# A change to a kernel

A Trainium2 kernel in raw Bass. Each change is traced through the code before it is run; then its result is given, and at the end why.

## The inputs

From the reference program:

~~~python
D_MODEL = 2048
BATCH = 1
SEQ = 256
DEPTH = 2
N_META = 16
N_A = DEPTH // 2
N_B = DEPTH - N_A
HG_KDIM = 128
HG_HEADS = D_MODEL // HG_KDIM
HG_FDIM = HG_HEADS * HG_KDIM
HG_VDIM = D_MODEL // HG_HEADS
CHUNK = 64
FOX_HEADS = 16
FOX_HDIM = D_MODEL // FOX_HEADS
Q_BLOCK = 128
EPS = 1e-6
MASK_VALUE = -1e30
DEPTH_2 = 1
HYENA_WIDTH = 1024
HYENA_ORDER = 2
HYENA_EMB = 33
HYENA_FILTER_HIDDEN = 64
HYENA_FAST_DECAY = 0.3
HYENA_SLOW_DECAY = 1.5
HYENA_TARGET = 1e-2
MLSTM_WIDTH = 1024
MLSTM_HEADS = 4
MLSTM_HEAD_DIM = MLSTM_WIDTH // MLSTM_HEADS
MLSTM_CHUNK = 128
N_MLSTM_GATES = 4 * MLSTM_HEADS
SHORT_CONV = 3
SHORT_CONV_CH = 3 * HYENA_WIDTH + 2 * MLSTM_WIDTH
IN_COLS = SHORT_CONV_CH + 2 * MLSTM_WIDTH + N_MLSTM_GATES + 2 * D_MODEL
FFN_HIDDEN = -(-8 * D_MODEL // (3 * 256)) * 256
RMS_EPS = 1e-6
_drawn_inputs = setup_inputs
def setup_inputs(seed=0):
    out = dict(first_inputs(seed))
    for name, value in second_inputs(seed + 1).items():
        if name != "x":
            out[name + "_2"] = value
    return out
def setup_inputs(seed=0):
    import zlib
    import numpy as np
    out = dict(_drawn_inputs(seed))
    spreads = {}
    factors = {'gamma_lb': 6.844,
     'a_norm': 3.129,
     'a_out_norm': 4.174,
     'kv_norm': 8.0,
     'fox_b_f': 4.451,
     'fox_k_norm': 8.0,
     'b_norm': 8.0,
     'b_q_norm': 8.0,
     'filt_freq1_2': 30.072,
     'filt_freq2_2': 30.968,
     'norm1_w_2': 8.0,
     'w_in_2': 3.483,
     'conv_w_2': 3.466,
     'conv_b_2': 64.0,
     'filt_w1_2': 3.624,
     'filt_b1_2': 4.386,
     'filt_w2_2': 3.616,
     'filt_b2_2': 8.0,
     'filt_w3_2': 3.584,
     'hyena_bias_2': 5.976,
     'mlstm_gate_bias_2': 64.0,
     'w_branch_a_2': 3.52,
     'w_branch_b_2': 64.0,
     'w_out_2': 3.473,
     'norm2_w_2': 64.0,
     'w_gate_up_2': 33.992,
     'w_down_2': 34.008}
    for name, (base, spread) in spreads.items():
        noise = np.random.default_rng([zlib.crc32(name.encode()), seed]).standard_normal(out[name].shape)
        drawn = base * np.exp(spread * noise) if base else spread * noise
        out[name] = jnp.asarray(drawn.astype(out[name].dtype))
    for name, factor in factors.items():
        out[name] = (out[name] * factor).astype(out[name].dtype)
    return out
~~~

## The kernel

This version passes the check below. Parts that the changes do not touch are left out, as marked.

~~~python
from contextlib import ExitStack
import numpy as np
import concourse.bass as bass
from concourse import mybir
F32 = mybir.dt.float32
F32R = mybir.dt.float32r
U32 = mybir.dt.uint32
ALU = mybir.AluOpType
ACT = mybir.ActivationFunctionType
X = mybir.AxisListType.X
P = 128
D = 2048
NT = D // P
META, SEQ = 16, 256
T = META + SEQ
HEADS = 16
HW = 1024
HT = HW // P
MH = 4
FFN = 5632
FT = FFN // P
# ... lines 22 to 25 left out
RING = 4
CHUNK = 1024
GROUP = 4
# ... lines 29 to 39 left out
TWO_PI_C = float(np.float32(2 * np.pi - TWO_PI_A - TWO_PI_B))
ROUND = 1.5 * 2 ** 23
PI_BELOW = 3.1415925
# ... lines 43 to 53 stand in the diff
        return self.c0 + gg * self.k_chunks + c
    def slot(self, gg, c):
        return self.first(gg, c) % RING
    def index(self, p, gg, c):
        return p * (2 * self.k_chunks) + self.first(gg, c)
    def landings(self, p, gg, c):
        return p * (2 * self.k_chunks // RING) + (self.first(gg, c) // RING + 1)
class Mini:
    def __init__(self, tok0, tokens):
        self.c0, self.tok0, self.tokens = Product.chunks, tok0, tokens
        self.use0 = list(Product.uses)
# ... lines 65 to 85 stand in the diff
    n_chunks = Product.chunks
    assert n_chunks % RING == 0 and tuple(stream.shape) == (n_chunks, P, CHUNK)
    pieces = {"a_in": 4, "a_out": 4, "kv": 4, "b_in": 4, "b_out": HEADS, "w2": 4, "branches": 4, "out2": 4,
# ... lines 89 to 91 left out
    for name, n in pieces.items():
        piece0[name], total = total, total + n
        x_split[name] = total
    with ExitStack() as ctx:
        sems = {}
        def S(name):
            if name not in sems:
                sems[name] = ctx.enter_context(nc.semaphore(name))
            return sems[name]
        def sb(stack, name, shape, dt=F32):
            return stack.enter_context(nc.sbuf_tensor(name, shape, dt))
        raw = [sb(ctx, f"raw{i}", [P, CHUNK]) for i in range(RING)]
        hi = [sb(ctx, f"hi{i}", [P, CHUNK], F32R) for i in range(RING)]
        lo = [sb(ctx, f"lo{i}", [P, CHUNK], F32R) for i in range(RING)]
# ... lines 106 to 108 left out
        small = sb(ctx, "small", [P, 2, T])
# ... lines 110 to 114 left out
        PS = ctx.enter_context(nc.psum_tensor("PS", [P, 8, 512], F32))
# ... lines 116 to 134 left out
        with ExitStack() as ph:
            y_win = sb(ph, "y_win", [P, 2, 2, 512])
            y_FB = sb(ph, "y_FB", [P, 2, 2, 512])
            y_SUM = sb(ph, "y_SUM", [P, 2, 512])
            y_K = sb(ph, "y_K", [P, 2, 2, 512])
            y_U = sb(ph, "y_U", [P, 2, 512])
# ... lines 141 to 148 stand in the diff
            AV = sb(ph, "AV", [P, NT, T])
            AZ = sb(ph, "AZ", [P, NT, T])
            AB = sb(ph, "AB", [P, NT, T])
            a_m = sb(ph, "a_m", [P, 2, T])
            gam = sb(ph, "gam", [P, 7, NT])
# ... lines 154 to 158 left out
        with ExitStack() as ph:
            BK = sb(ph, "BK", [P, NT, T])
            BV = sb(ph, "BV", [P, NT, T])
            BQ = sb(ph, "BQ", [P, NT, SEQ])
            BZ = sb(ph, "BZ", [P, NT, SEQ])
# ... lines 164 to 180 left out
        with ExitStack() as ph:
            MG = sb(ph, "MG", [P, 2 * NT, SEQ])
            HY = sb(ph, "HY", [P, 3 * HT, SEQ])
            MO = sb(ph, "MO", [P, HT, SEQ])
            with ExitStack() as sub:
                MV = sb(sub, "MV", [P, HT, SEQ])
                QK = sb(sub, "QK", [P, 2 * HT, SEQ])
                ml_m = sb(sub, "ml_m", [P, 2, 2, SEQ])
                dftm = sb(sub, "dftm", [P, 4, 2, SEQ])
                m_C = sb(sub, "m_C", [P, 16])
            with ExitStack() as sub:
                w3_0 = sb(sub, "w3_0", [FILT, 4, 512])
# ... lines 193 to 203 stand in the diff
        for name in ("a_in", "a_out", "kv", "b_in", "w2", "out2", "gate_up"):
            prod[name].x_ready = piece0[name]
        prod["br_b"].x_ready = piece0["branches"]
        prod["br_a"].x_ready = piece0["branches"] + 2
        prod["b_in"].full_rms = True
        sums_after = [prod["a_in"], prod["kv"], prod["w2"], prod["gate_up"], prod["down"]]
# ... lines 210 to 212 left out
        hi_ready, lo_ready, chunk_used = S("hi_ready"), S("lo_ready"), S("chunk_used")
        bank_free = [S("bank_free0"), S("bank_free1")]
        def group_done(eng, q, p, gg):
# ... lines 216 to 221 stand in the diff
                    if then is before and c in early:
                        early[c]()
# ... lines 224 to 244 stand in the diff
            def weights(slot, chunk_at):
                sp.dma_start(raw[slot][:, :].unsqueeze(1), stream.rearrange("c p n -> p c n")[:, chunk_at, :])\
                    .then_inc(landed[slot], 16)
# ... lines 248 to 258 left out
            for q in range(4):
                sp.wait_ge(S("result_ready"), q + 1)
                sp.dma_start(out[:, 4 * q:4 * q + 4, :], H[:, 4 * q:4 * q + 4, META:]).then_inc(S("stored"), 16)
            sp.wait_ge(S("stored"), 64)
        @block.gpsimd
        def _(gp):
# ... lines 265 to 268 left out
            def fold_squares(i, scratch, n):
                for half in range(2):
                    gp.wait_ge(S("squares"), 4 * i + 2 * half + 2)
# ... lines 272 to 276 left out
                gp.tensor_tensor(t, t, scratch[:, 8:12, 0:n], ALU.add).then_inc(S("squares_adding"), 1)
                gp.wait_ge(S("squares_adding"), 3 * i + 3)
                t = scratch[:, 0:2, 0:n]
                gp.tensor_tensor(t, t, scratch[:, 2:4, 0:n], ALU.add).then_inc(S("squares_folded"), 1)
# ... lines 281 to 304 left out
        def _(act):
# ... lines 306 to 312 left out
            def chunk(q, p, gg, c):
# ... lines 314 to 316 left out
                act.activation(hi[s][:, :], raw[s][:, :], ACT.Copy).then_inc(hi_ready, 1)
            def mini(m):
                for c in range(2):
                    k = m.c0 + c
                    act.wait_ge(landed[k % RING], 16 * (k // RING + 1))
                    act.wait_ge(chunk_used, k + 1)
# ... lines 323 to 331 stand in the diff
            def squares(q, scratch, tok0, n):
                act.activation(scratch[:, 4 * q:4 * q + 4, 0:n], H[:, 4 * q:4 * q + 4, tok0:tok0 + n],
                               ACT.Square).then_inc(S("squares"), 1)
            def scaled_input(name, i, scratch, tok0, n):
                act.wait_ge(chunk_used, prod[name].c0 + RING)
                for q in range(4):
                    act.wait_ge(S("xg_ready"), 16 * i[0] + 4 * q + 4)
                    act.activation(XH[:, 4 * q:4 * q + 4, 0:n], scratch[:, 4 * q:4 * q + 4, 0:n], ACT.Copy)\
# ... lines 340 to 352 left out
            def a_piece(k):
                def do():
                    act.wait_ge(S("xg_ready"), 4 * k + 4)
                    act.activation(XH[:, 4 * k:4 * k + 4, :], AB[:, 4 * k:4 * k + 4, :], ACT.Copy).then_inc(S("xh_ready"), 1)
# ... lines 357 to 373 left out
            def with_log(after, quarter):
                def both(p, gg):
                    after(p, gg)
                    if gg == 0:
                        act.wait_ge(S("a_forget"), 4 * quarter + 4)
                        act.activation(AB[:, 4 * quarter:4 * quarter + 4, :], AF[:, 4 * quarter:4 * quarter + 4, :],
                                       ACT.Ln).then_inc(S("a_log"), 1)
                return both
            tail = follow(act, q, chunk, lambda: None,
                          [(2, fs[0]), (2, fs[1])] + [(1, with_log(fs[2 + i // 2], i)) for i in range(4)], a_mid,
                          early=a_early)
# ... lines 385 to 391 left out
            def a_mix():
# ... lines 393 to 396 left out
                for i in range(HEADS + 2):
                    if i + 1 < HEADS:
                        a_exps(i + 1)
                    if i < HEADS:
# ... lines 401 to 404 left out
                        act.activation(a_VT[s][:, 0:256], PS[:, s, 128:384], ACT.Copy).then_inc(S("a_v"), 1)
                        act.activation(a_VT[s][0:16, 256:384], PS[0:16, s, 0:128], ACT.Copy).then_inc(S("a_v"), 1)
                    if i >= 2:
# ... lines 408 to 412 left out
                        act.activation(AQ[:, h, :], PS[:, 7, 0:T], ACT.Copy).then_inc(S("a_oe"), 1)
# ... lines 414 to 416 left out
                for g in range(4):
                    act.wait_ge(S("a_gated"), g + 1)
                    act.activation(XH[:, 4 * g:4 * g + 4, :], AQ[:, 4 * g:4 * g + 4, :], ACT.Copy)\
                        .then_inc(S("xh_ready"), 1)
            follow(act, prod["a_out"], chunk, a_mix, [(2, nothing)])
            follow(act, prod["kv"], chunk, lambda: scaled_input("kv", (1, 1), AB, 0, T), [(4, nothing)],
                   lambda: rms(1, T))
            mini(prod["fl"])
            def b_mid():
                act.wait_ge(S("f_abs"), 1)
                own(act.activation(F_row[:, 2, :], F_row[:, 1, :], ACT.Exp, scale=-1.0))
# ... lines 428 to 434 stand in the diff
                    if h >= 2:
                        act.wait_ge(S("b_sum"), h - 1)
                    act.activation(b_SQ[h % 2][:, 0:T], BK[:, h, :], ACT.Square).then_inc(S("b_sq"), 1)
                    act.activation(b_SQ[h % 2][:, T:T + SEQ], BQ[:, h, :], ACT.Square).then_inc(S("b_sq"), 1)
# ... lines 439 to 443 left out
                for i in range(HEADS + 2):
                    if i < HEADS:
# ... lines 446 to 449 left out
                        act.activation(b_VT[s][:, 0:256], PS[:, 4, 128:384], ACT.Copy).then_inc(S("b_v"), 1)
                        act.activation(b_VT[s][0:16, 256:384], PS[0:16, 4, 0:128], ACT.Copy).then_inc(S("b_v"), 1)
# ... lines 452 to 456 left out
                    if 1 <= i <= HEADS:
# ... lines 458 to 461 left out
                        act.activation(b_PT[h % 2][:, 0:256], PS[:, 6, 0:256], ACT.Copy).then_inc(S("b_pta"), 1)
                    if i >= 2:
                        h = i - 2
                        act.wait_ge(S("b_y"), h + 1)
# ... lines 466 to 477 stand in the diff
                act.wait_ge(S("m_gates_scaled"), 1)
                for d in range(2):
                    for k in range(2):
                        r = 32 * (2 * d + k)
                        act.activation(MR[:, d, k, :], small[r:r + MH, 0, 0:SEQ], ACT.Identity,
# ... lines 483 to 493 left out
                act.activation(m_C[:, :], PS[:, 2, 0:16], ACT.Copy).then_inc(S("m_c"), 1)
# ... lines 495 to 511 left out
                def turned(u):
                    act.wait_ge(S("y_ut"), u + 1)
                    act.activation(y_U[:, :, :], PS[:, 2:4, :], ACT.Copy).then_inc(S("y_u"), 1)
# ... lines 515 to 525 left out
                    turned(u)
                for k in range(4):
                    src = (MO if k < 2 else HY)[:, 4 * (k % 2):4 * (k % 2) + 4, :]
# ... lines 529 to 561 stand in the diff
        def _(dve):
            n_self = [0]
            def own(ins, name=None, count=None):
                if name is None:
# ... lines 566 to 574 left out
            def chunk(q, p, gg, c):
# ... lines 576 to 580 left out
            def mini(m):
                for c in range(2):
# ... lines 583 to 585 left out
                    dve.tensor_tensor(lo[k % RING][:, :], raw[k % RING][:, :], hi[k % RING][:, :].bitcast(F32),
                                      ALU.subtract).then_inc(lo_ready, 1)
            def nothing(p, gg):
# ... lines 589 to 600 stand in the diff
                        .then_inc(S("xg_ready"), 1)
            def residual(q, gain, scratch, tok0, n):
# ... lines 603 to 608 stand in the diff
                        gained(2 * p + gg, gain, scratch, tok0, n)
                return after
            def scaled_input(name, gain, scratch, tok0, n, missing):
                for k in range(4 - missing, 3):
                    gained(k, gain, scratch, tok0, n)
# ... lines 614 to 618 left out
            def lo_piece(name, k, src, n):
                dve.wait_ge(S("xh_ready"), piece0[name] + k + 1)
                dve.tensor_tensor(XL[:, 4 * k:4 * k + 4, 0:n], src, XH[:, 4 * k:4 * k + 4, 0:n].bitcast(F32),
                                  ALU.subtract).then_inc(S("xl_ready"), 1)
# ... lines 623 to 644 left out
            def a_piece(k):
                def do():
                    dve.wait_ge(S(f"h_landed{k}"), 16)
                    gained(k, "a_norm", AB, 0, T)
                    lo_piece("a_in", k, AB[:, 4 * k:4 * k + 4, :], T)
# ... lines 650 to 652 left out
            def a_mid():
# ... lines 654 to 657 left out
                dve.tensor_tensor(gam[:, 1, :], g0, gam[:, 0, :], ALU.subtract).then_inc(S("gam_diff"), 1)
                dve.tensor_tensor(gam[:, 2, :], g1, gam[:, 0, :], ALU.subtract).then_inc(S("gam_diff"), 1)
# ... lines 660 to 664 left out
            def forget(quarter):
                hs = range(4 * quarter, 4 * quarter + 4)
                evacuate = scaled(q, AV, 4) if quarter < 2 else scaled(q, AZ, 6)
                def after(p, gg):
                    evacuate(p, gg)
                    if gg == 0:
                        if quarter == 0:
                            dve.wait_ge(S("masks_a_landed"), 16)
                        dve.wait_ge(S("a_act"), 8)
                        for h in hs:
                            dve.tensor_scalar(AF[:, h, :], AF[:, h, :], gam[:, 6, h:h + 1], gam[:, 5, h:h + 1],
                                              ALU.mult, ALU.add).then_inc(S("a_forget"), 1)
                        dve.wait_ge(S("a_log"), quarter + 1)
                        dve.tensor_scalar(AF[:, 4 * quarter:4 * quarter + 4, :], AF[:, 4 * quarter:4 * quarter + 4, :],
                                          -1.0, 1.0, ALU.mult, ALU.add).then_inc(S("a_keys"), 1)
                        for h in hs:
                            dve.tensor_tensor_scan(AB[:, h, :], a_m[:, 1, :], AB[:, h, :], 0.0, ALU.mult, ALU.add)\
                                .then_inc(S("a_summed"), 1)
                return after
            tail = follow(dve, q, chunk, lambda: None, [(2, scaled(q, AQ, 0)), (2, scaled(q, AF, 2))]
                          + [(1, forget(i)) for i in range(4)], a_mid,
                          early=a_early)
            def a_diffs(h):
# ... lines 688 to 690 left out
                chunks = AB[:, h, META:].rearrange("p (c t) -> p c t", c=4)
                middle = AB[:, h, META + 31::64].unsqueeze(2).to_broadcast([P, 4, 64])
                last = AB[:, h, META + 63::64].unsqueeze(2).to_broadcast([P, 4, 64])
                dve.tensor_tensor(w[:, 0, META:].rearrange("p (c t) -> p c t", c=4), chunks, middle, ALU.subtract)\
                    .then_inc(S("a_diff"), 1)
                dve.tensor_copy(w[:, 0, 0:META], AB[:, h, 0:META]).then_inc(S("a_diff"), 1)
                dve.tensor_tensor(w[:, 2, META:].rearrange("p (c t) -> p c t", c=4), last, chunks, ALU.subtract)\
                    .then_inc(S("a_diff"), 1)
                dve.tensor_tensor(w[:, 2, 0:META], AB[:, h, META - 1:META].to_broadcast([P, META]), AB[:, h, 0:META],
                                  ALU.subtract).then_inc(S("a_diff"), 1)
# ... lines 701 to 705 left out
            def a_mix():
# ... lines 707 to 754 left out
                for g in range(5):
                    if g < 4:
# ... lines 757 to 762 left out
                        dst = AQ[:, 4 * g:4 * g + 4, :]
                        dve.tensor_tensor(dst, dst, AZ[:, 4 * g:4 * g + 4, :], ALU.mult).then_inc(S("a_gated"), 1)
                    if g >= 1:
                        k = g - 1
                        dve.wait_ge(S("xh_ready"), piece0["a_out"] + g)
                        dve.tensor_tensor(XL[:, 4 * k:4 * k + 4, :], AQ[:, 4 * k:4 * k + 4, :],
                                          XH[:, 4 * k:4 * k + 4, :].bitcast(F32), ALU.subtract).then_inc(S("xl_ready"), 1)
# ... lines 770 to 781 left out
            def b_input():
# ... lines 783 to 785 left out
                dve.sem_inc(bank_free[0], 1)
# ... lines 787 to 793 left out
            def b_mid():
# ... lines 795 to 805 left out
            def b_logits(h):
# ... lines 807 to 812 left out
                for i, (a, b) in enumerate(((0, 144), (144, 416))):
                    dve.scalar_tensor_tensor(out=b_L[s][:, a:b], in0=PS[:, 2 + s, a:b],
                                             scalar=b_FQ[:, HEADS * i + h:HEADS * i + h + 1],
                                             in1=fox_m[:, a:b], op0=ALU.add, op1=ALU.add).then_inc(S("b_logit"), 1)
# ... lines 817 to 833 left out
            def b_mix():
# ... lines 835 to 843 left out
                dve.wait_ge(S("b_act"), 4)
                b_qk_norm(0)
                for i in range(HEADS + 3):
# ... lines 847 to 859 left out
                    if 2 <= i <= HEADS + 1:
                        h = i - 2
                        dve.wait_ge(S("b_o"), h + 1)
                        dve.tensor_tensor(b_Y[h % 3][:, :], PS[:, 7, 0:SEQ], BZ[:, h, :], ALU.mult).then_inc(S("b_y"), 1)
                    if i >= 3:
                        h = i - 3
                        dve.wait_ge(S("xh_ready"), piece0["b_out"] + h + 1)
                        dve.tensor_tensor(XL[:, h, 0:SEQ], b_Y[h % 3][:, :], XH[:, h, 0:SEQ].bitcast(F32),
                                          ALU.subtract).then_inc(S("xl_ready"), 1)
            tail_b = follow(dve, prod["b_out"], chunk, b_mix, [(2, residual(prod["b_out"], "norm1", MG, META, SEQ))])
            q = prod["w2"]
# ... lines 871 to 881 stand in the diff
                        return rest[:, j, a:b]
                    def col(name, j, k=0):
                        return par[:, bass.ds(p * 8 + (4 * gg + j + COLS[name] + 40 * k), 1)]
                    steps = p * 24 + 12 * gg
                    for j in range(GROUP):
                        dve.tensor_scalar(dst(j, 0, SEQ), src(j, 0, SEQ), col("conv_w", j, 1), col("conv_b", j),
                                          ALU.mult, ALU.add).then_inc(S("conv_step"), 1)
                    dve.wait_ge(S("conv_step"), steps + 4)
                    for j in range(GROUP):
                        dve.scalar_tensor_tensor(out=dst(j, 1, SEQ), in0=src(j, 0, SEQ - 1), scalar=col("conv_w", j, 0),
                                                 in1=dst(j, 1, SEQ), op0=ALU.mult, op1=ALU.add)\
                            .then_inc(S("conv_step"), 1)
                    dve.wait_ge(S("conv_step"), steps + 8)
                    for j in range(GROUP):
                        dve.scalar_tensor_tensor(out=dst(j, 0, SEQ - 1), in0=src(j, 1, SEQ), scalar=col("conv_w", j, 2),
                                                 in1=dst(j, 0, SEQ - 1), op0=ALU.mult, op1=ALU.add)\
                            .then_inc(S("conv_step"), 1)
                    dve.wait_ge(S("conv_step"), steps + 12)
# ... lines 900 to 903 left out
            tail_w2 = follow(dve, q, chunk, w2_input,
# ... lines 905 to 907 left out
            def mlstm():
# ... lines 909 to 911 left out
                dve.sem_inc(bank_free[0], 1)
# ... lines 913 to 930 left out
                for n in range(2 * MH + 1):
                    if n < 2 * MH:
# ... lines 933 to 936 left out
                        dve.tensor_tensor(m_NM[s][:, :, :], PS[:, 2 + s, 0:SEQ].unsqueeze(1).to_broadcast([P, 2, SEQ]),
                                          ml_m[:, d, :, :], ALU.add).then_inc(S("m_arg"), 1)
# ... lines 939 to 956 left out
                for h in range(MH):
# ... lines 958 to 965 left out
                    if h == 0:
                        dve.wait_ge(S("m_o"), 2)
                    dve.tensor_tensor(y, y, fw, ALU.mult).then_inc(S("m_out"), 1)
            def hyena():
# ... lines 970 to 1004 left out
                def gated(u):
                    half, o = u // 2, u % 2
# ... lines 1007 to 1019 left out
                for u in range(4):
# ... lines 1021 to 1023 left out
                    if u == 3:
                        for k in range(2):
                            lo_piece("branches", k, MO[:, 4 * k:4 * k + 4, :], SEQ)
                    gated(u)
            def mixers():
                mlstm()
                hyena()
                for k in (2, 3):
# ... lines 1032 to 1049 stand in the diff
                lo_piece("out2", k, MG[:, 4 * k:4 * k + 4, :], SEQ)
            tail_b = follow(dve, prod["br_b"], chunk, mixers, [(2, branch(prod["br_b"], False))], at=3,
                            early={2: tail_w2})
            tail2 = follow(dve, prod["br_a"], chunk, tail_b, [(2, branch(prod["br_a"], True))])
            def split_mixed():
                tail2()
                for k in (2, 3):
                    mixed_piece(k)
            tail_o = follow(dve, prod["out2"], chunk, split_mixed, [(2, residual(prod["out2"], "norm2", g_scratch, META, SEQ))])
            q = prod["gate_up"]
            def ffn_input():
                tail_o()
# ... lines 1062 to 1079 stand in the diff
            rms(4, SEQ)
            dve.wait_ge(S("xg_ready"), 6 * 16)
            for k in range(4):
                dve.tensor_tensor(H[:, 4 * k:4 * k + 4, META:], f_xg[:, 4 * k:4 * k + 4, :], rs, ALU.mult)\
# ... lines 1084 to 1094 stand in the diff
                        for c in range(q.k_chunks):
                            s = q.slot(gg, c)
                            pe.wait_ge(lo_ready, q.index(p, gg, c) + (RING + 1))
                            for kk in range(2):
                                k = 2 * c + kk
                                x = q.x_tile + k
                                if first and gg == 0 and k % pieces[2] == 0:
# ... lines 1102 to 1110 stand in the diff
                if pieces is None:
                    pieces = ("xl_ready", q.x_ready, 4)
                pair(0, True)
                with pe.Fori(1, q.pairs) as p:
                    pair(p, False)
            def mini(m):
                pe.wait_ge(bank_free[0], m.use0[0] + 1)
                for c in range(2):
                    s = (m.c0 + c) % RING
                    pe.wait_ge(lo_ready, m.c0 + c + RING + 1)
# ... lines 1121 to 1128 stand in the diff
                    pe.wait_ge(bank_free[1], sums_after[i].use0[1] + 1)
                else:
                    pe.wait_ge(bank_free[0], sums_after[i].use0[0] + 3)
                tiles_left = 2 if i < 4 else NT
                for k in range(tiles_left):
                    if i < 4 and k == 0:
                        pe.wait_ge(S("squares_folded"), i + 1)
                    elif i == 4 and k % 4 == 0:
                        pe.wait_ge(S("squares"), 4 * i + k // 4 + 1)
# ... lines 1138 to 1143 left out
            pe.sem_inc(bank_free[0], 1)
            pe.sem_inc(bank_free[1], 1)
# ... lines 1146 to 1212 left out
            for gg in range(2):
                pe.wait_ge(bank_free[gg], prod["a_out"].use0[gg] + 1)
# ... lines 1215 to 1235 left out
            for gg in range(2):
                pe.wait_ge(bank_free[gg], prod["b_out"].use0[gg] + 1)
# ... lines 1238 to 1312 left out
            for gg in range(2):
                pe.wait_ge(bank_free[gg], prod["br_b"].use0[gg] + (1 if gg else 0))
# ... lines 1315 to 1328 left out
            pe.wait_ge(S("m_qk"), 4)
            pe.wait_ge(bank_free[0], prod["br_b"].use0[0] + 1)
# ... lines 1331 to 1440 left out
                    y_turn(u + 1)
            product(prod["br_b"], between={3: lambda: pe.wait_ge(S("y_out"), 4)})
# ... lines 1443 to 1449 stand in the diff
    return w.reshape(k // 256, 2, P, n // 512, 512).transpose(3, 0, 2, 1, 4).reshape(-1, P, CHUNK)
def mini_tiles(w, places):
    wide = np.zeros((D, P), w.dtype)
# ... lines 1453 to 1533 left out
~~~

## The check

Each version is built for the chip and then run in the instruction-level simulator with its race detector on. The run must end, and the outputs must be finite and agree with the reference within bounds. A version can fail by a data race, a semaphore race, a deadlock, NaN or inf, wrong values, a read of memory that it has not written, or a refusal by the build. The simulator fills memory that was never written with NaN and refuses most reads of bytes that still belong to an earlier tile.

## Change 1, to the kernel above

~~~diff
--- before.py
+++ after.py
@@ -43,11 +43,19 @@
 class Product:
     chunks = 0
     uses = [0, 0]
-    def __init__(self, pairs, k_chunks, tok0, tokens, x_tile=0):
+    halves = 0
+    sums = 0
+    def __init__(self, pairs, k_chunks, tok0, tokens, x_tile=0, residual=False):
         self.c0, self.pairs, self.k_chunks = Product.chunks, pairs, k_chunks
         self.tok0, self.tokens, self.x_tile = tok0, tokens, x_tile
         self.use0 = list(Product.uses)
         self.full_rms = False
+        self.two = 2 * tokens <= 512
+        self.half0, self.sum0 = Product.halves, Product.sums
+        if self.two:
+            Product.sums += 2 * pairs
+            if not residual:
+                Product.halves += 2 * pairs
         Product.chunks += 2 * pairs * k_chunks
         Product.uses = [u + pairs for u in Product.uses]
     def first(self, gg, c):
@@ -65,21 +73,21 @@
         Product.chunks += 2
         Product.uses = [Product.uses[0] + 1, Product.uses[1]]
 def layout():
-    Product.chunks, Product.uses = 0, [0, 0]
+    Product.chunks, Product.uses, Product.halves, Product.sums = 0, [0, 0], 0, 0
     p = {}
     p["a_in"] = Product(8, 8, 0, T)
     p["a_out"] = Product(2, 8, 0, T)
     p["kv"] = Product(4, 8, 0, T)
     p["fl"] = Mini(0, T)
     p["b_in"] = Product(4, 8, META, SEQ)
-    p["b_out"] = Product(2, 8, 0, SEQ)
+    p["b_out"] = Product(2, 8, 0, SEQ, residual=True)
     p["w2"] = Product(11, 8, 0, SEQ)
     p["gates"] = Mini(0, SEQ)
     p["br_b"] = Product(2, 4, 0, SEQ)
     p["br_a"] = Product(2, 4, 0, SEQ, x_tile=HT)
-    p["out2"] = Product(2, 8, 0, SEQ)
+    p["out2"] = Product(2, 8, 0, SEQ, residual=True)
     p["gate_up"] = Product(11, 8, 0, SEQ)
-    p["down"] = Product(2, 22, 0, SEQ)
+    p["down"] = Product(2, 22, 0, SEQ, residual=True)
     return p
 def program(nc, stream, h_in, params, consts, masks_a, mask_fox, mask_ml, dft, windows, z_pos, w1, w2, w3, out):
     prod = layout()
@@ -141,8 +149,8 @@
         with ExitStack() as ph:
             f_xg = sb(ph, "f_xg", [P, NT, SEQ])
             f_sq = sb(ph, "f_sq", [P, NT, SEQ])
-        XH = sb(ctx, "XH", [P, NT, T], F32R)
-        XL = sb(ctx, "XL", [P, NT, T], F32R)
+        XX = sb(ctx, "XX", [P, NT, 2, T], F32R)
+        XH, XL = XX[:, :, 0, :], XX[:, :, 1, :]
         with ExitStack() as ph:
             AQ = sb(ph, "AQ", [P, NT, T])
             AF = sb(ph, "AF", [P, NT, T])
@@ -193,11 +201,13 @@
                 y_T = [sb(sub, f"y_T{s}", [P, 2, 512]) for s in range(2)]
                 w3_1 = sb(sub, "w3_1", [FILT, 4, 512])
             w3_t = (w3_0, w3_1)
+            with ExitStack() as sub:
+                br_t = [sb(sub, f"br_t{s}", [P, GROUP, SEQ]) for s in range(2)]
         with ExitStack() as ph:
             with ExitStack() as sub:
                 g_scratch = sb(sub, "g_scratch", [P, NT, SEQ])
-            GH = sb(ph, "GH", [P, FT, SEQ], F32R)
-            GL = sb(ph, "GL", [P, FT, SEQ], F32R)
+            GG = sb(ph, "GG", [P, FT, 2, SEQ], F32R)
+            GH, GL = GG[:, :, 0, :], GG[:, :, 1, :]
             g_s = sb(ph, "g_s", [P, GROUP, SEQ])
             g_p = sb(ph, "g_p", [P, GROUP, SEQ])
         block = ctx.enter_context(nc.Block())
@@ -216,6 +226,8 @@
             eng.wait_ge(chunk_used, q.index(p, gg, q.k_chunks - 1) + (RING + 1))
         def bank_group(gg, n):
             return PS[:, 4 * gg:4 * gg + GROUP, 0:n]
+        def bank_halves(gg):
+            return PS[:, 4 * gg:4 * gg + GROUP, SEQ:2 * SEQ]
         def follow(eng, q, chunk, before, parts, mid=lambda: None, at=2, early={}):
             def group(p, gg, then):
                 for c in range(q.k_chunks):
@@ -224,21 +236,31 @@
                     chunk(q, p, gg, c)
                     if c == (at if then is before else 2):
                         then()
+                    if c == min(5, q.k_chunks - 1) and then is not before:
+                        late[0]()
+                        late[0] = nothing_late
+            def nothing_late():
+                pass
+            late = [nothing_late]
+            def do(after, p, gg):
+                late[0] = after(p, gg) or nothing_late
+            def both(after, p, gg):
+                (after(p, gg) or nothing_late)()
             then, p0 = before, 0
             for pairs, after in parts:
                 group(p0, 0, then)
                 if p0 == 0:
                     mid()
-                group(p0, 1, lambda: after(p0, 0))
+                group(p0, 1, lambda: do(after, p0, 0))
                 if pairs == 2:
-                    group(p0 + 1, 0, lambda: after(p0, 1))
-                    group(p0 + 1, 1, lambda: after(p0 + 1, 0))
+                    group(p0 + 1, 0, lambda: do(after, p0, 1))
+                    group(p0 + 1, 1, lambda: do(after, p0 + 1, 0))
                 elif pairs > 2:
                     with eng.Fori(p0 + 1, p0 + pairs) as p:
-                        group(p, 0, lambda: after(p - 1, 1))
-                        group(p, 1, lambda: after(p, 0))
+                        group(p, 0, lambda: do(after, p - 1, 1))
+                        group(p, 1, lambda: do(after, p, 0))
                 p0 += pairs
-                then = (lambda last, do: lambda: do(last, 1))(p0 - 1, after)
+                then = (lambda last, of: lambda: both(of, last, 1))(p0 - 1, after)
             return then
         @block.sync
         def _(sp):
@@ -323,9 +345,26 @@
                     act.activation(hi[k % RING][:, :], raw[k % RING][:, :], ACT.Copy).then_inc(hi_ready, 1)
             def through(q, dst, p_first, func, name):
                 def after(p, gg):
-                    act.wait_ge(bank_free[gg], p + (q.use0[gg] + 2))
-                    t = dst[:, bass.ds((p - p_first) * 8 + 4 * gg, 4), 0:q.tokens]
-                    act.activation(t, t, func).then_inc(S(name), 1)
+                    def tiles():
+                        return dst[:, bass.ds((p - p_first) * 8 + 4 * gg, 4), 0:q.tokens]
+                    def activate():
+                        if q.two:
+                            act.wait_ge(S("sum_scaled"), 2 * p + (q.sum0 + gg + 1))
+                        else:
+                            act.wait_ge(bank_free[gg], p + (q.use0[gg] + 2))
+                        t = tiles()
+                        act.activation(t, t, func).then_inc(S(name), 1)
+                    if not q.two:
+                        return activate()
+                    half(q, p, gg, tiles)
+                    return activate
+                return after
+            def half(q, p, gg, dst):
+                group_done(act, q, p, gg)
+                act.activation(dst(), bank_halves(gg), ACT.Copy).then_inc(S("half_copied"), 1)
+            def halves(q, dst, p_first):
+                def after(p, gg):
+                    half(q, p, gg, lambda: dst[:, bass.ds((p - p_first) * 8 + 4 * gg, 4), 0:q.tokens])
                 return after
             def nothing(p, gg):
                 pass
@@ -428,7 +467,7 @@
                 act.activation(F_row[:, 3, :], F_row[:, 2, :], ACT.Ln, bias=ones[0:HEADS, 0:1]).then_inc(S("f_ln"), 1)
             q = prod["b_in"]
             tail_b = follow(act, q, chunk, lambda: scaled_input("b_in", (2, None), BN, META, SEQ),
-                            [(2, nothing), (2, through(q, BZ, 2, ACT.Silu, "b_act"))], b_mid, at=1)
+                            [(2, halves(q, BQ, 0)), (2, through(q, BZ, 2, ACT.Silu, "b_act"))], b_mid, at=1)
             def b_mix():
                 tail_b()
                 for h in range(HEADS):
@@ -466,12 +505,18 @@
                         act.activation(XH[:, h, 0:SEQ], b_Y[h % 3][:, :], ACT.Copy).then_inc(S("xh_ready"), 1)
             follow(act, prod["b_out"], chunk, b_mix, [(2, nothing)])
             q = prod["w2"]
+            def conv_half(p, gg):
+                act.wait_ge(S("conv_step"), p * 24 + 12 * gg)
+                half(q, p, gg, lambda: MG[:, 2 * NT - GROUP:2 * NT, :])
             def silu_qk(p, gg):
-                act.wait_ge(S("conv_step"), p * 24 + (12 * gg + 12))
-                dst = QK[:, bass.ds((p - 3) * 8 + 4 * gg, 4), :]
-                act.activation(dst, dst, ACT.Silu).then_inc(S("m_qk"), 1)
+                conv_half(p, gg)
+                def activate():
+                    act.wait_ge(S("conv_step"), p * 24 + (12 * gg + 12))
+                    dst = QK[:, bass.ds((p - 3) * 8 + 4 * gg, 4), :]
+                    act.activation(dst, dst, ACT.Silu).then_inc(S("m_qk"), 1)
+                return activate
             tail_w2 = follow(act, q, chunk, lambda: scaled_input("w2", (3, 2), MG, META, SEQ),
-                             [(3, nothing), (2, silu_qk), (1, nothing), (1, through(q, MO, 6, ACT.Sigmoid, "m_o")),
+                             [(3, conv_half), (2, silu_qk), (1, halves(q, MV, 5)), (1, through(q, MO, 6, ACT.Sigmoid, "m_o")),
                               (4, through(q, MG, 7, ACT.Sigmoid, "merge_gates"))], lambda: rms(2, SEQ))
             mini(prod["gates"])
             def mixers():
@@ -529,33 +574,57 @@
                     if k == 2:
                         act.wait_ge(S("y_out"), 4)
                     act.activation(XH[:, 4 * k:4 * k + 4, 0:SEQ], src, ACT.Copy).then_inc(S("xh_ready"), 1)
-            follow(act, prod["br_b"], chunk, mixers, [(2, nothing)], at=3, early={2: tail_w2})
+            def branch_half(q):
+                def after(p, gg):
+                    act.wait_ge(S("branch_taken"), q.half0 - prod["br_b"].half0 + 2 * p + gg - 1)
+                    half(q, p, gg, lambda: br_t[gg][:, :, :])
+                return after
+            def first_branch_half(q):
+                def after(p, gg):
+                    if p == 0:
+                        half(q, p, gg, lambda: br_t[gg][:, :, :])
+                    else:
+                        branch_half(q)(p, gg)
+                return after
+            tail_br = follow(act, prod["br_b"], chunk, mixers, [(2, first_branch_half(prod["br_b"]))], at=3,
+                             early={2: tail_w2})
             def mixed_piece(k):
                 act.wait_ge(S("mixed"), k + 1)
                 act.wait_ge(chunk_used, prod["br_a" if k < 2 else "out2"].c0 + RING)
                 act.activation(XH[:, 4 * k:4 * k + 4, 0:SEQ], MG[:, 4 * k:4 * k + 4, :], ACT.Copy)\
                     .then_inc(S("xh_ready"), 1)
             def mixed_group(p, gg):
+                branch_half(prod["br_a"])(p, gg)
                 if p == 0:
                     mixed_piece(gg)
-            follow(act, prod["br_a"], chunk, lambda: None, [(2, mixed_group)])
+            tail_br = follow(act, prod["br_a"], chunk, tail_br, [(2, mixed_group)])
             def split_mixed():
+                tail_br()
                 for k in (2, 3):
                     mixed_piece(k)
             follow(act, prod["out2"], chunk, split_mixed, [(2, nothing)])
             q = prod["gate_up"]
             def gate_up(p, gg):
                 if gg == 0:
-                    act.wait_ge(bank_free[0], p + (q.use0[0] + 2))
-                    act.activation(g_s[:, :, :], g_s[:, :, :], ACT.Silu).then_inc(S("g_silu"), 1)
+                    act.wait_ge(S("g_prod"), p)
+                    half(q, p, 0, lambda: g_s[:, :, :])
+                    def activate():
+                        act.wait_ge(S("sum_scaled"), 2 * p + (q.sum0 + 1))
+                        act.activation(g_s[:, :, :], g_s[:, :, :], ACT.Silu).then_inc(S("g_silu"), 1)
                 else:
-                    act.wait_ge(S("g_prod"), p + 1)
-                    act.activation(GH[:, bass.ds(p * 4, 4), :], g_p[:, :, :], ACT.Copy).then_inc(S("gh_ready"), 1)
+                    act.wait_ge(S("gl_ready"), p)
+                    half(q, p, 1, lambda: g_p[:, :, :])
+                    def activate():
+                        act.wait_ge(S("g_prod"), p + 1)
+                        act.activation(GH[:, bass.ds(p * 4, 4), :], g_p[:, :, :], ACT.Copy).then_inc(S("gh_ready"), 1)
+                return activate
             tail_gu = follow(act, q, chunk, lambda: scaled_input("gate_up", (4, 3), g_scratch, META, SEQ),
                              [(11, gate_up)], lambda: rms(3, SEQ))
             def final_squares(p, gg):
-                act.wait_ge(bank_free[gg], p + (prod["down"].use0[gg] + 2))
-                squares(2 * p + gg, f_sq, META, SEQ)
+                def square():
+                    act.wait_ge(bank_free[gg], p + (prod["down"].use0[gg] + 2))
+                    squares(2 * p + gg, f_sq, META, SEQ)
+                return square
             follow(act, prod["down"], chunk, tail_gu, [(2, final_squares)])()
             rms(4, SEQ)
         @block.vector
@@ -589,12 +658,23 @@
                 pass
             def scaled(q, dst, p_first):
                 def after(p, gg):
-                    group_done(dve, q, p, gg)
-                    rs = small[:, 1, T - q.tokens:T] if q.full_rms else small[:, 1, 0:q.tokens]
-                    dve.tensor_tensor(dst[:, bass.ds((p - p_first) * 8 + 4 * gg, 4), 0:q.tokens],
-                                      bank_group(gg, q.tokens), rs.unsqueeze(1).to_broadcast([P, GROUP, q.tokens]),
-                                      ALU.mult).then_inc(bank_free[gg], 1)
+                    def tiles():
+                        return dst[:, bass.ds((p - p_first) * 8 + 4 * gg, 4), 0:q.tokens]
+                    rs = (small[:, 1, T - q.tokens:T] if q.full_rms else small[:, 1, 0:q.tokens])\
+                        .unsqueeze(1).to_broadcast([P, GROUP, q.tokens])
+                    if q.two:
+                        both_halves(q, p, gg, tiles)
+                        t = tiles()
+                        dve.tensor_tensor(t, t, rs, ALU.mult).then_inc(S("sum_scaled"), 1)
+                    else:
+                        group_done(dve, q, p, gg)
+                        dve.tensor_tensor(tiles(), bank_group(gg, q.tokens), rs, ALU.mult).then_inc(bank_free[gg], 1)
                 return after
+            def both_halves(q, p, gg, dst):
+                dve.wait_ge(S("half_copied"), 2 * p + (q.half0 + gg + 1))
+                t = dst()
+                dve.tensor_tensor(t, t, bank_group(gg, q.tokens), ALU.add).then_inc(bank_free[gg], 1)
+                dve.wait_ge(bank_free[gg], p + (q.use0[gg] + 2))
             def gained(k, gain, scratch, tok0, n):
                 for t in range(4 * k, 4 * k + 4):
                     dve.tensor_scalar(scratch[:, t, 0:n], H[:, t, tok0:tok0 + n], pc(gain, t), None, ALU.mult)\
@@ -603,6 +683,9 @@
                 def after(p, gg):
                     group_done(dve, q, p, gg)
                     dst = H[:, p * 8 + 4 * gg:p * 8 + 4 * gg + 4, T - q.tokens:T]
+                    if q.two:
+                        dve.tensor_tensor(dst, dst, bank_halves(gg), ALU.add).then_inc(S("sum_scaled"), 1)
+                        dve.wait_ge(S("sum_scaled"), q.sum0 + 2 * p + gg + 1)
                     dve.tensor_tensor(dst, dst, bank_group(gg, q.tokens), ALU.add).then_inc(bank_free[gg], 1)
                     dve.wait_ge(bank_free[gg], p + (q.use0[gg] + 2))
                     if (p, gg) != (1, 1):
@@ -871,11 +954,10 @@
             def conv(dst_tiles, tile0):
                 rest = MG[:, 2 * NT - GROUP:2 * NT, :]
                 def after(p, gg):
-                    group_done(dve, q, p, gg)
-                    dve.tensor_tensor(rest, bank_group(gg, SEQ),
-                                      small[:, 1, 0:SEQ].unsqueeze(1).to_broadcast([P, GROUP, SEQ]), ALU.mult)\
-                        .then_inc(bank_free[gg], 1)
-                    dve.wait_ge(bank_free[gg], p + (q.use0[gg] + 2))
+                    both_halves(q, p, gg, lambda: rest)
+                    dve.tensor_tensor(rest, rest, small[:, 1, 0:SEQ].unsqueeze(1).to_broadcast([P, GROUP, SEQ]),
+                                      ALU.mult).then_inc(S("sum_scaled"), 1)
+                    dve.wait_ge(S("sum_scaled"), 2 * p + (q.sum0 + gg + 1))
                     def dst(j, a, b):
                         return dst_tiles[:, bass.ds(p * 8 + (4 * gg + j - tile0), 1), a:b].rearrange("p o t -> p (o t)")
                     def src(j, a, b):
@@ -1032,18 +1114,20 @@
                     lo_piece("branches", k, HY[:, 4 * (k - 2):4 * (k - 2) + 4, :], SEQ)
             def branch(q, second):
                 def after(p, gg):
-                    group_done(dve, q, p, gg)
                     a = MG[:, bass.ds(p * 8 + 4 * gg, 4), :]
                     b = MG[:, bass.ds(p * 8 + (4 * gg + NT), 4), :]
+                    t = br_t[gg][:, :, :]
+                    both_halves(q, p, gg, lambda: t)
+                    n = q.half0 - prod["br_b"].half0 + 2 * p + gg + 1
                     if second:
-                        dve.tensor_tensor(a, a, bank_group(gg, SEQ), ALU.mult).then_inc(bank_free[gg], 1)
-                        dve.wait_ge(bank_free[gg], p + (q.use0[gg] + 2))
+                        dve.tensor_tensor(a, a, t, ALU.mult).then_inc(S("branch_taken"), 1)
+                        dve.wait_ge(S("branch_taken"), n)
                         dve.tensor_tensor(a, a, b, ALU.add).then_inc(S("mixed"), 1)
                         if p == 0:
-                            mixed_piece(gg)
+                            return lambda: mixed_piece(gg)
                     else:
                         dve.wait_ge(S("merge_gates"), 8)
-                        dve.tensor_tensor(b, b, bank_group(gg, SEQ), ALU.mult).then_inc(bank_free[gg], 1)
+                        dve.tensor_tensor(b, b, t, ALU.mult).then_inc(S("branch_taken"), 1)
                 return after
             def mixed_piece(k):
                 dve.wait_ge(chunk_used, prod["br_a" if k < 2 else "out2"].c0 + RING)
@@ -1062,18 +1146,19 @@
                 scaled_input("gate_up", "norm2", g_scratch, META, SEQ, 1)
             rs = small[:, 1, 0:SEQ].unsqueeze(1).to_broadcast([P, GROUP, SEQ])
             def gate_up(p, gg):
-                group_done(dve, q, p, gg)
-                if gg == 0:
-                    dve.tensor_tensor(g_s[:, :, :], bank_group(0, SEQ), rs, ALU.mult).then_inc(bank_free[0], 1)
-                else:
-                    dve.tensor_tensor(g_p[:, :, :], bank_group(1, SEQ), rs, ALU.mult).then_inc(bank_free[1], 1)
-                    dve.wait_ge(bank_free[1], p + (q.use0[1] + 2))
+                t = (g_s, g_p)[gg][:, :, :]
+                both_halves(q, p, gg, lambda: t)
+                dve.tensor_tensor(t, t, rs, ALU.mult).then_inc(S("sum_scaled"), 1)
+                if gg == 1:
+                    dve.wait_ge(S("sum_scaled"), 2 * p + (q.sum0 + 2))
                     dve.wait_ge(S("g_silu"), p + 1)
                     dve.tensor_tensor(g_p[:, :, :], g_s[:, :, :], g_p[:, :, :], ALU.mult).then_inc(S("g_prod"), 1)
-                    dve.wait_ge(S("gh_ready"), p + 1)
-                    dve.tensor_tensor(GL[:, bass.ds(p * 4, 4), :], g_p[:, :, :],
-                                      GH[:, bass.ds(p * 4, 4), :].bitcast(F32), ALU.subtract).then_inc(S("gl_ready"), 1)
-                    dve.wait_ge(S("gl_ready"), p + 1)
+                    def low():
+                        dve.wait_ge(S("gh_ready"), p + 1)
+                        dve.tensor_tensor(GL[:, bass.ds(p * 4, 4), :], g_p[:, :, :],
+                                          GH[:, bass.ds(p * 4, 4), :].bitcast(F32), ALU.subtract)\
+                            .then_inc(S("gl_ready"), 1)
+                    return low
             tail_gu = follow(dve, q, chunk, ffn_input, [(11, gate_up)], lambda: rms(3, SEQ))
             follow(dve, prod["down"], chunk, tail_gu, [(2, residual(prod["down"], "norm_f", f_xg, META, SEQ))])()
             gained(3, "norm_f", f_xg, META, SEQ)
@@ -1084,11 +1169,14 @@
                     .then_inc(S("result_ready"), 1)
         @block.tensor
         def _(pe):
-            def passes(bank, n, w_hi, w_lo, x_hi, x_lo, start, stop):
-                pe.matmul(PS[:, bank, 0:n], w_hi, x_hi, start=start, stop=False)
-                pe.matmul(PS[:, bank, 0:n], w_hi, x_lo, start=False, stop=False)
-                return pe.matmul(PS[:, bank, 0:n], w_lo, x_hi, start=False, stop=stop)
-            def product(q, xh=XH, xl=XL, between={}, pieces=None):
+            def passes(bank, n, w_hi, w_lo, x, start, stop):
+                pe.matmul(PS[:, bank, 0:n], w_hi, x[:, 0], start=start, stop=False)
+                pe.matmul(PS[:, bank, 0:n], w_hi, x[:, 1], start=False, stop=False)
+                return pe.matmul(PS[:, bank, 0:n], w_lo, x[:, 0], start=False, stop=stop)
+            def passes_two(bank, n, w_hi, w_lo, x, start, stop):
+                pe.matmul(PS[:, bank, 0:2 * n], w_hi, x, start=start, stop=stop, skip_group_check=True)
+                return pe.matmul(PS[:, bank, 0:n], w_lo, x[:, 0], start=False, stop=stop, skip_group_check=True)
+            def product(q, xx=XX, between={}, pieces=None):
                 def pair(p, first):
                     for gg in range(2):
                         pe.wait_ge(bank_free[gg], p + (q.use0[gg] + 1))
@@ -1102,9 +1190,9 @@
                                     pe.wait_ge(S(pieces[0]), pieces[1] + k // pieces[2] + 1)
                                 for j in range(GROUP):
                                     col = slice(512 * kk + 128 * j, 512 * kk + 128 * j + 128)
-                                    ins = passes(4 * gg + j, q.tokens, hi[s][:, col], lo[s][:, col],
-                                                 xh[:, x, 0:q.tokens], xl[:, x, 0:q.tokens],
-                                                 k == 0, k == 2 * q.k_chunks - 1)
+                                    ins = (passes_two if q.two else passes)(
+                                        4 * gg + j, q.tokens, hi[s][:, col], lo[s][:, col],
+                                        xx[:, x, :, 0:q.tokens], k == 0, k == 2 * q.k_chunks - 1)
                             ins.then_inc(chunk_used, 1)
                             if first and gg == 0 and c in between:
                                 between[c]()
@@ -1121,8 +1209,8 @@
                     for kk in range(8):
                         k = 8 * c + kk
                         col = slice(128 * kk, 128 * kk + 128)
-                        ins = passes(0, m.tokens, hi[s][:, col], lo[s][:, col], XH[:, k, 0:m.tokens],
-                                     XL[:, k, 0:m.tokens], k == 0, k == NT - 1)
+                        ins = passes(0, m.tokens, hi[s][:, col], lo[s][:, col], XX[:, k, :, 0:m.tokens],
+                                     k == 0, k == NT - 1)
                     ins.then_inc(chunk_used, 1)
             def squares_sum(i, scratch, n):
                 if i < 4:
@@ -1443,7 +1531,7 @@
             product(prod["br_a"])
             product(prod["out2"])
             product(prod["gate_up"], between={5: lambda: squares_sum(3, g_scratch, SEQ)})
-            product(prod["down"], GH, GL, pieces=("gl_ready", 0, 4))
+            product(prod["down"], GG, pieces=("gl_ready", 0, 4))
             squares_sum(4, f_sq, SEQ)
 def tiles(w):
     k, n = w.shape
~~~

### Trace

1. The diff in order.
- `Product`: new counters `halves` and `sums`, flag `two`, offsets `half0` and `sum0`; `layout` marks b_out, out2 and down as residual.
- Memory: XH/XL become views of `XX [P,16,2,272]`; GH/GL become views of `GG [P,44,2,256]`; `br_t` is added, two tiles of 4 KiB per partition.
- `bank_halves(gg)`: columns 256:512 of four banks. `follow` gains a deferred `late` callback at chunk `min(5, k_chunks-1)`.
- ACT: `through`, `half`, `halves`, `conv_half`, `silu_qk`, `branch_half`, `mixed_group`, `gate_up`, `final_squares`; semaphores `half_copied`, `sum_scaled`, `branch_taken`.
- DVE: `scaled`, `both_halves`, `residual`, `conv`, `branch`, `gate_up` with deferred `low`.
- PE: `passes` takes a joint operand; `passes_two` writes `0:2n`, then `0:n`.

2. Offsets by hand. `two = 2 * tokens <= 512` is false at 272 tokens, so a_in, a_out and kv add nothing. At 256 tokens it is true. For (half0, sum0): b_in (0,0), b_out (8,8), w2 (8,12), br_b (30,34), br_a (34,38), out2 (38,42), gate_up (38,46), down (60,68). Mini changes neither count.

3. PE. Does the second matmul add to the right data? In `passes_two` the first k has start=True over 512 columns, which is one whole bank of 2 KiB. It writes w_hi·x_hi in 0:256 and w_hi·x_lo in 256:512. The w_lo matmul with start=False then adds into 0:256. The Trainium skill's PSUM page says that a start clears the bits of the bank and sets those of the written columns, so this accumulates properly. Output width 512 meets the limit. The moving operand `xx[:, x, :, 0:256]` is one partition dimension plus [2,256], with steps T (or SEQ) and 1: 512 elements, all inside the row. Both operands are F32R in SBUF. `skip_group_check=True` covers the w_lo matmul of the last k, which adds into 0:256 after the 512-column matmul has already had stop=True. This closes as far as the printed lines go.

4. Can ACT and DVE collide on a bank? ACT waits `group_done`, reads 256:512 and increments `half_copied` on the activation. DVE waits `half_copied >= 2 * p + (q.half0 + gg + 1)`, then reads 0:256 and increments `bank_free`, for which PE waits. For b_in p=0 gg=0 the wait is 1; for w2 p=10 gg=1 it is 20+8+2 = 30, the count after 8+22 copies. ACT copies every group of b_in (2+2 pairs), w2 (3+2+1+1+4 = 11), br_b, br_a and gate_up. The reads are ordered. In a residual both reads are DVE's. No collision.

5. Are destinations free for the half copies? `conv_half` waits `conv_step >= p * 24 + 12 * gg`, so the previous group's twelve steps that read `rest` have ended. For br_t the reuse wait is `half0 - br_b.half0 + 2p + gg - 1`: br_b (1,0) waits for 1, br_a (0,0) for 3, which is the taking of br_b (1,0), the former user of `br_t[0]`. The first copies in br_b follow `group_done`, hence PE's preceding mixer matmuls in order, including reads of aliased `w3_0`. For gate_up, `g_s` at pair p waits `g_prod >= p` and `g_p` waits `gl_ready >= p`; the last readers have ended. These close.

6. Does `late` create a cycle? During gate_up group (p,1), ACT at c=2 copies group (p,0); DVE at c=2 adds and scales; ACT at c=5 waits `sum_scaled >= 2p + 47` and does Silu. DVE needs `g_silu >= p+1` only at c=2 of the next group, and ACT's copy for (p,1) needs, besides `group_done`, only `gl_ready >= p`. Then ACT's c=5 needs `g_prod`, and DVE's c=5 needs `gh_ready`. Every group consumes its own callback, also inside the Fori. In br_a with 4 chunks the callback falls at c=3; ACT there copies the half before it waits for `mixed`. No cycle through `late`, given matching counts.

7. Do the `sum_scaled` counts match their offsets? The name is new, so every increment is in the diff: `scaled` for two-products, `residual`, `conv`, DVE `gate_up`. b_in gives at most 8, b_out gives 4 (waits 9 to 12, met one by one), and w2 gives at most 22, one per group. The running value after w2 is at most 34. ACT's last w2 wait is 20+12+2 = 34, consistent.

8. Branches: DVE `branch` runs `both_halves`, which increments only `bank_free[gg]`, then
`dve.tensor_tensor(b, b, t, ALU.mult).then_inc(S("branch_taken"), 1)` or, in the second product, `branch_taken` and `mixed`. Neither path increments `sum_scaled`. Yet the constructor does `Product.sums += 2 * pairs` for br_b and br_a, 4 each. Could an ACT instruction supply the eight? ACT only waits on that name; its increments are `half_copied` and named activations. So the value at the start of out2 is at most 34 while `out2.sum0` is 42.

9. First group of out2, p=0 gg=0. DVE executes the add of `bank_halves(0)` with `.then_inc(S("sum_scaled"), 1)`, making 35 at most, then `dve.wait_ge(S("sum_scaled"), q.sum0 + 2 * p + gg + 1)`, which is 43. All increments of that semaphore are DVE's own, and its later ones stand behind this wait in its program. The value can never reach 43. PE runs out of freed banks and `lo` chunks, ACT waits for ring slots and sync for `result_ready`.

10. Remaining places. `final_squares` still waits on `bank_free`, which the second residual add increments, and is sound on its own. br_t needs 8 KiB in a stack level that reuses space, so growth is small. Left-out DVE lines 900 to 907 hold the w2 parts, but they can give no more than one increment per group, so the bound of 34 stands.

11. Weighing: the only fault found is certain on every schedule. The joint-operand matmuls, bank sharing and earlier counts hold up to out2. The forecast is that the DVE stops in the first residual group of out2, waiting for 43 on a semaphore that stands at 35, with the run ending as a deadlock. A refusal of the new matmul form by the builder is the remaining doubt.

Verdict before the run: it deadlocks (chance of passing: 2 in 100).

### Result

The version deadlocked.

~~~text
DeadlockException: Deadlock detected!
simulate(): machine quiescent with 49 timeline(s) still parked — deadlock:
  core 0 I-14023: parked on SemWait { wait: SyncWait { sync_type: semaphore, id: 105, ant_name: Some("lo_ready"), wait_mode: sem_ge_imm, wait_value: Some(548), wait_reg: None }, receive_overhead_ns: 29 }
  core 0 I-140
~~~

## Trying a fix

Step 9 found it, with step 8's count. `lo_ready` 548 asks for chunk 543, out2 (0,1) c=3; DVE stops after c=2, waiting `sum_scaled` 43. The message is cut before that. Since br_b and br_a never increment it, `Product.sums` must skip them; `halves` is correct.

~~~diff
--- before.py
+++ after.py
@@ -86,4 +86,5 @@
     p["br_b"] = Product(2, 4, 0, SEQ)
     p["br_a"] = Product(2, 4, 0, SEQ, x_tile=HT)
+    Product.sums = p["br_b"].sum0
     p["out2"] = Product(2, 8, 0, SEQ, residual=True)
     p["gate_up"] = Product(11, 8, 0, SEQ)
~~~

The added line takes the eight counts of the branches back, so `sum0` becomes 34 for out2, 38 for gate_up and 60 for down, equal to the increments before each. The first residual then waits for 35 and gets it. No memory or instruction is added. The risk is a fault hidden behind the stop: the deferred gate_up steps, the joint `GG` operand of down, or the final values. Their printed waits close by hand, so a pass is likely. Chance of passing: 87 in 100.

The patched version passed the check.

The pass confirms the cause: with `Product.sums` set back to `p["br_b"].sum0`, every later wait meets its count, and no fault hidden behind the stop appeared, though the patched version was not run on a chip. The patch cures the fault and gives up no part of the change. It relies on `br_b` and `br_a` standing together in `layout`; a flag in the constructor would serve too.

## Why change 1 failed

The rule comes from the code: a `wait_ge` passes only if the increments that the program really makes reach its value, so an offset kept at layout may count only those. Before the change the only counted wait that `residual` made between its add and the work after it was on `bank_free`, with `use0`; each product's evacuation increments that semaphore once per group, the branches included, so layout and program agreed. A chip executing the failing program would also wait for ever (not run).

The trace in hindsight. The forecast was right. Steps 8 and 9 decided it, and their sums recount correctly. Step 9 is false in two details. One is "PE runs out of freed banks and `lo` chunks". The reported wait lies inside group (0,1), before the next `bank_free` wait, so only the `lo` chunk was missing. The other is that sync waits for `result_ready`: chunks of `out2`, `gate_up` and `down` were still to be loaded into the ring of four, so sync was most likely held in its weight loads, which appear to come before that wait (their loop is left out). Step 10's bound for w2 leaned on left-out lines; the stall exactly at `out2` and the pass of the patched version, whose offsets keep 22 for w2, agree with it. The failing run already settles the doubt in step 11: the build accepted the joint-operand matmuls. The trace named no second fault, and the patched version showed none.

To carry over. When a change offsets semaphore waits by a running count kept at layout, check for each product that the program really makes as many increments as the layout adds for it, especially for products evacuated by their own code path.
